# A change to a kernel

A Trainium2 kernel in Tile for eight cores. Each change is traced through the code before it is run; then its result is given, and at the end why.

## The inputs

From the reference program:

~~~python
D_MODEL = 1024
BATCH = 1
SEQ = 256
DEPTH = 1
GRID_W = 64
CTX_LEN = 256
HGRN_HEADS = 4
HGRN_DK = 128
HGRN_DV = 128
HGRN_W = HGRN_HEADS * HGRN_DK
GLA_HEADS = 4
GLA_DK = 64
GLA_DV = 128
GLA_WK = GLA_HEADS * GLA_DK
GLA_WV = GLA_HEADS * GLA_DV
GLA_GATE_RANK = 16
GLA_GATE_NORMALIZER = 16.0
CHUNK = 64
IN_SIZES = (HGRN_W, HGRN_W, HGRN_W, HGRN_W, HGRN_W,
            GLA_WK, GLA_WK, GLA_WV, GLA_GATE_RANK, GLA_GATE_RANK, GLA_WV,
            D_MODEL, D_MODEL)
IN_DIM = sum(IN_SIZES)
N_EXPERTS = 32
TOP_K = 4
D_EXPERT = 1024
SWIGLU_LIMIT = 7.0
SWIGLU_ALPHA = 1.702
MOE_BLOCK = 256
NORM_EPS = 1e-6
kernel_name = "hybrid_hgrn2_gla_moe_prefix_dit"
_drawn_inputs = setup_float32
def setup_float32(seed: int = 0) -> dict:
    key = jax.random.key(0)
    ks = jax.random.split(key, 27)
    nrm = lambda k, shape, s: jax.random.normal(k, shape, jnp.float32) * s
    gain = lambda k, shape: 1.0 + 0.02 * jax.random.normal(k, shape, jnp.float32)
    D, E, F = D_MODEL, N_EXPERTS, D_EXPERT
    return {
        "x": nrm(ks[0], (BATCH, SEQ, D), 1.0),
        "c": nrm(ks[1], (BATCH, D), 1.0),
        "ctx": nrm(ks[2], (BATCH, CTX_LEN, D), 1.0),
        "c_ctx": nrm(ks[3], (D,), 1.0),
        "w_ada": nrm(ks[4], (DEPTH, D, 6 * D), 0.5 * D ** -0.5),
        "b_ada": nrm(ks[5], (DEPTH, 6 * D), 0.01),
        "g_pre_mix": gain(ks[6], (DEPTH, D)),
        "g_post_mix": gain(ks[7], (DEPTH, D)),
        "g_pre_ffn": gain(ks[8], (DEPTH, D)),
        "g_post_ffn": gain(ks[9], (DEPTH, D)),
        "w_in": nrm(ks[10], (DEPTH, D, IN_DIM), D ** -0.5),
        "hgrn_lb": nrm(ks[11], (DEPTH + 1, 2, HGRN_W), 0.1),
        "hgrn_norm_w": gain(ks[12], (DEPTH, HGRN_DV)),
        "gla_gk_w2": nrm(ks[13], (DEPTH, 2, GLA_GATE_RANK, GLA_WK), GLA_GATE_RANK ** -0.5),
        "gla_gk_b": nrm(ks[14], (DEPTH, 2, GLA_WK), 0.1),
        "gla_norm_w": gain(ks[15], (DEPTH, GLA_DV)),
        "w_up_a": nrm(ks[16], (DEPTH, HGRN_W, D), HGRN_W ** -0.5),
        "w_up_b": nrm(ks[17], (DEPTH, GLA_WV, D), GLA_WV ** -0.5),
        "w_o": nrm(ks[18], (DEPTH, D, D), D ** -0.5),
        "w_router": nrm(ks[19], (DEPTH, D, E), D ** -0.5),
        "b_router": nrm(ks[20], (DEPTH, E), 0.01),
        "w_gate": nrm(ks[21], (DEPTH, E, D, F), D ** -0.5),
        "b_gate": nrm(ks[22], (DEPTH, E, F), 0.01),
        "w_up": nrm(ks[23], (DEPTH, E, D, F), D ** -0.5),
        "b_up": nrm(ks[24], (DEPTH, E, F), 0.01),
        "w_down": nrm(ks[25], (DEPTH, E, F, D), F ** -0.5),
        "b_down": nrm(ks[26], (DEPTH, E, D), 0.01),
    }
def setup_float32(seed=0):
    import zlib
    import numpy as np
    out = dict(_drawn_inputs(seed))
    spreads = {}
    factors = {'g_post_mix': 4.354,
     'g_post_ffn': 8.0,
     'hgrn_norm_w': 7.767,
     'gla_norm_w': 4.674,
     'b_router': 2.9,
     'b_gate': 8.0,
     'b_up': 8.0,
     'b_down': 8.0}
    for name, (base, spread) in spreads.items():
        noise = np.random.default_rng([zlib.crc32(name.encode()), seed]).standard_normal(out[name].shape)
        drawn = base * np.exp(spread * noise) if base else spread * noise
        out[name] = __import__('jax').numpy.asarray(drawn.astype(out[name].dtype))
    for name, factor in factors.items():
        out[name] = (out[name] * factor).astype(out[name].dtype)
    return out
def setup_inputs():
    return {k: jnp.asarray(v).astype(jnp.bfloat16) for k, v in setup_float32(0).items()}
~~~

## The kernel

This version passes the check below.

~~~python
import numpy as np
import concourse.bass as bass
import concourse.tile as tile
from concourse import mybir
F32 = mybir.dt.float32
F16 = mybir.dt.float16
BF = mybir.dt.bfloat16
U16 = mybir.dt.uint16
I32 = mybir.dt.int32
AF = mybir.ActivationFunctionType
OP = mybir.AluOpType
AX = mybir.AxisListType
P = 128
EPS = 1e-6
CAP = 128
GROUPS = [list(range(8))]
def input_shard_spec():
    k = ("core_a", "core_b", "hbm")
    e = (None, k, None, None)
    b = (None, k, None)
    return {
        "w_gate": e, "w_up": e, "w_down": e, "b_gate": b, "b_up": b, "b_down": b,
        "w_up_a": (None, None, k), "w_up_b": (None, None, k), "w_o": b,
    }
def _consts():
    p = np.arange(P)[:, None]
    q = np.arange(P)[None, :]
    f32 = [np.eye(P)]
    f32.append(((p // 64 == q // 64) & (p % 16 == q % 16)) * 1.0)
    f32 += [np.where(p < 64, 1.0, -1.0), np.where(p < 64, -1.0, 1.0), np.where(p < 64, 0.0, -1.0), np.where(p < 64, 1.0, 0.0)]
    f16 = [np.eye(P), (p < q) * 1.0, np.broadcast_to(q - 1000.0, (P, P))]
    for ql in range(2):
        f16.append((np.arange(32)[None, :] == ql * 16 + p % 16) * 1.0)
    f16.append(np.concatenate([np.repeat(np.eye(4), P, axis=1), np.zeros((P - 4, 4 * P))]))
    same = p // 64 == q // 64
    msk = [same & (p <= q)] * 4 + [same & (p >= q)] * 4
    cat = lambda l, d: np.ascontiguousarray(np.concatenate(l, axis=1).astype(d))
    return cat(f32, np.float32), cat(f16, np.float16), cat([m * 1 for m in msk], np.uint16)
class Arena:
    def __init__(self, pool, base, end):
        self.pool, self.at, self.end = pool, base, end
    def __call__(self, name, shape, dt, at=None):
        n = int(np.prod(shape[1:])) * SZ[dt]
        n = (n + 31) // 32 * 32
        if at is None:
            at = self.at
            self.at += n
        assert at + n <= self.end, (name, at, n, self.end)
        return self.pool.tile(shape, dt, name=name, tag=name, offset=at)
SZ = {F32: 4, F16: 2, BF: 2, U16: 2, I32: 4}
def kernel(tc, ins, outs):
    nc = tc.nc
    V, A, T, G, S = nc.vector, nc.scalar, nc.tensor, nc.gpsimd, nc.sync
    out = outs[0]
    t32, t16, tmk = _consts()
    ctab, ctab16, ctabm = nc.inline_tensor(t32, name="ctab"), nc.inline_tensor(t16, name="ctab16"), nc.inline_tensor(tmk, name="ctabm")
    SYNC = mybir.DependencyInfo(mybir.DependencyClass.Sync, mybir.DependencyReason.DATA)
    with tc.sbuf_pool(name="sb", bufs=1) as sb, tc.psum_pool(name="ps", bufs=1) as pp, tc.manual_schedule():
        SLOT = 16384
        NS = 10
        XB = NS * SLOT + 11 * 1024 + 512
        hi = Arena(sb, NS * SLOT, XB)
        xa = Arena(sb, XB, 212800)
        lo = Arena(sb, 5 * SLOT, 8 * SLOT)
        lo2 = Arena(sb, 8 * SLOT, NS * SLOT)
        pcount = [0]
        def ps(shape, dt, bank, name=None):
            pcount[0] += 1
            nm = name or f"ps{pcount[0]}"
            return pp.tile(shape, dt, name=nm, tag=nm, offset=bank * 2048)
        def after(ins_, dep):
            tc.add_manual_dep(ins_.ins, dep.ins.name, SYNC, reason="order")
        cc, blocks = [None], []
        def open_(outs_, n):
            blocks.append(tc.collective(replica_groups=GROUPS, shared_outs=[o[:] for o in outs_], sems=n))
            cc[0] = blocks[-1].__enter__()
        def close():
            blocks.pop().__exit__(None, None, None)
        ctb = hi("ctb", [P, 260], F32)
        idf, blk = ctb[:, 0:128], ctb[:, 128:256]
        s_, ns_, nb_, fm_ = (ctb[:, 256 + k : 257 + k] for k in range(4))
        cth = hi("cth", [P, 960], F16)
        idh, tri, iot = cth[:, 0:128], cth[:, 128:256], cth[:, 256:384]
        selR = [cth[:, 384 + 32 * k : 416 + 32 * k] for k in range(2)]
        sel4 = cth[0:4, 448:960].rearrange("p (e n) -> p e n", e=4)
        ones = hi("ones", [P, P], F32)
        oneh = hi("oneh", [P, P], F16)
        idb = hi("idb", [P, P], BF)
        epst = hi("epst", [P, 1], F32)
        vc = lo("vc", [16, P], BF)
        v1 = lo("v1", [56, P], BF)
        v2 = lo("v2", [P, P], BF)
        xt = lo("xt", [P, 4, 1024], BF)
        wada1 = lo("wada1", [P, 8, 256], BF)
        SCR = lo.at
        scr = lo("scr", [P, 1024], BF)
        scr2 = lo("scr2", [P, 1024], BF)
        dg = lo("dg", [P, 2, 4, P], F16)
        ma1 = hi("ma1", [P, 8, 4], F32)
        open_([ma1], 1)
        A.preload_act_table_set("natural_log_exp_and_others")
        pids = S.partition_id()
        pidg = G.partition_id()
        A.dma_start(out=vc[0:8, :], in_=ins["c"][0].rearrange("(k p) -> k p", p=P))
        A.dma_start(out=vc[8:16, :], in_=ins["c_ctx"].rearrange("(k p) -> k p", p=P))
        A.dma_start(out=ctb[:], in_=ctab[:, :])
        wav = ins["w_ada"][0].rearrange("(k p) f -> p k f", p=P)
        S.dma_start(out=wada1[:], in_=wav[:, :, bass.ds(pids * 256, 256)])
        A.dma_start(out=xt[:, 0:2, :], in_=ins["ctx"][0].rearrange("(t p) d -> p t d", p=P))
        S.dma_start(out=v1[8:56, :], in_=ins["b_ada"][0].rearrange("(k p) -> k p", p=P))
        S.dma_start(out=v1[0:8, :], in_=ins["g_pre_mix"][0].rearrange("(k p) -> k p", p=P))
        A.dma_start(out=xt[:, 2:4, :], in_=ins["x"][0].rearrange("(t p) d -> p t d", p=P))
        V.memset(epst[:], EPS)
        V.memset(v2[:], 0.0)
        wiv = ins["w_in"][0].rearrange("(k p) f -> p k f", p=P)
        def pair(dst, lo_, width, reg, n):
            return [S.dma_start(out=dst(d), in_=wiv[:, :, bass.ds(reg + (lo_ + d * width), n)]) for d in range(2)]
        wz = lo("wz", [P, 8, 2, 64], BF)
        wr = lo("wr", [P, 8, 32], BF)
        w2 = lo("w2", [32, P], BF)
        wg = lo("wg", [P, 8, 2, P], BF)
        wq = lo("wq", [P, 8, P], BF)
        wv = lo("wv", [P, 8, 2, 128], BF)
        wog = lo("wog", [P, 8, P], BF)
        wmg = lo("wmg", [P, 8, 2, 128], BF)
        wada2 = lo("wada2", [P, 8, 512], BF)
        G.memset(w2[:], 0.0)
        G.memset(wg[:], 0.0)
        V.memset(ones[:], 1.0)
        V.memset(oneh[:], 1.0)
        G.dma_start(out=w2[0:16, 0:32], in_=ins["gla_gk_w2"][0, 0][:, bass.ds(pidg * 32, 32)])
        G.dma_start(out=w2[16:32, 64:96], in_=ins["gla_gk_w2"][0, 1][:, bass.ds(pidg * 32, 32)])
        G.dma_start(out=v2[32:34, :].rearrange("l (d c) -> l d c", d=2), in_=ins["hgrn_lb"][:, :, bass.ds(pidg * 64, 64)])
        G.dma_start(
            out=v2[34:35, :].rearrange("l (d c) -> l d c", d=2)[:, :, 0:32],
            in_=ins["gla_gk_b"][0:1, :, bass.ds(pidg * 32, 32)],
        )
        HF = lo2.at
        hf = lo2("hf", [P, 8, 256], F32)
        hT = lo2("hT", [P, 8, 512], F16)
        hL = lo2("hL", [P, 8, 256], F16)
        V.tensor_copy(idb[:], idf)
        pc_ = ps([P, 16], BF, 0)
        T.transpose(pc_[:], vc[:], idb[0:16, 0:16])
        ce = hi("ce", [P, 16], F32)
        cf = hi("cf", [P, 16], F32)
        cT = hi("cT", [P, 2, 2, 8], F16)
        A.activation(ce[:], pc_[:], AF.Exp, scale=-1.0)
        V.tensor_scalar(ce[:], ce[:], 1.0, None, OP.add)
        V.reciprocal(ce[:], ce[:])
        V.tensor_tensor(cf[:], pc_[:], ce[:], OP.mult)
        V.tensor_copy(cT[:, 0].rearrange("p a k -> p (a k)"), cf[:])
        V.tensor_tensor(cT[:, 1].rearrange("p a k -> p (a k)"), cf[:], cT[:, 0].rearrange("p a k -> p (a k)"), OP.subtract)
        pm1 = ps([P, 2, 2, 2], F32, 1)
        for j in range(2):
            for k in range(8):
                T.matmul(pm1[:, j].rearrange("p h a -> p (h a)"), lhsT=wada1[:, k, j * 128 : (j + 1) * 128], rhs=cT[:, :, :, k].rearrange("p h a -> p (h a)"), start=k == 0, stop=k == 7)
        md1 = hi("md1", [P, 2, 2], F32)
        V.tensor_copy(md1[:], pm1[:, :, 0])
        V.tensor_tensor(md1[:], md1[:], pm1[:, :, 1], OP.add)
        def send(i, dst, src, **kw):
            return cc[0].remote_dma_broadcast_einops(kw.pop("view", dst), src, remote_sem=cc[0].sems[i], **kw)
        def recv(i, dst, inc):
            cc[0].wait_inc(cc[0].sems[i], inc, acquire=[dst])
        inc = send(0, ma1[:], md1[:].rearrange("p a b -> p (a b)"), repeat="R p f -> S p R f")
        trig1 = cc[0].last_trigger
        recv(0, ma1[:], inc)
        close()
        hp = pids // 2
        sp_ = pids % 2
        hpg = pidg // 2
        v1b = lo("v1b", [26, P], BF)
        mk = xa("mk", [P, 2, 4, P], U16)
        late = [S.dma_start(out=wr[:], in_=wiv[:, :, 3584:3616])]
        late += pair(lambda d: wz[:, :, d, :], 512, 512, pids * 64, 64)
        late += pair(lambda d: wv[:, :, d, :], 1536, 1536, hp * 128, 128)
        late += pair(lambda d: wg[:, :, d, 0:32], 2560, 256, pids * 32, 32)
        late += [S.dma_start(out=wq[:, :, 0:64], in_=wiv[:, :, bass.ds(pids * 64, 64)])]
        late += [S.dma_start(out=wada2[:], in_=wav[:, :, bass.ds(pids * 512 + 2048, 512)])]
        late += [S.dma_start(out=wog[:], in_=wiv[:, :, bass.ds(hp * 128 + sp_ * (3616 - 2048) + 2048, 128)])]
        late += pair(lambda d: wmg[:, :, d, :], 4128, 1024, pids * 128, 128)
        for d in late[:3]:
            after(d, trig1)
        G.dma_start(out=cth[:], in_=ctab16[:, :])
        G.dma_start(out=mk[:], in_=ctabm[:, :].rearrange("p (d c i) -> p d c i", d=2, c=4))
        for r, nm in ((0, "g_post_mix"), (8, "g_pre_ffn"), (16, "g_post_ffn")):
            G.dma_start(out=v1b[r : r + 8, :], in_=ins[nm][0].rearrange("(k p) -> k p", p=P))
        G.dma_start(out=v1b[24:25, :], in_=ins["hgrn_norm_w"][:, :])
        G.dma_start(out=v1b[25:26, :], in_=ins["gla_norm_w"][:, :])
        slots = []
        loads = []
        def load(e, m, at, paced=True):
            w = sb.tile([P, 8, 1024], BF, name=f"ew{len(slots)}", tag=f"ew{len(slots)}", offset=at)
            src = ins[("w_gate", "w_up", "w_down")[m]][0, e].rearrange("(k p) f -> p k f", p=P)
            for q in range(8):
                d = S.dma_start(out=w[:, q : q + 1, :], in_=src[:, q : q + 1, :])
                if paced:
                    after(d, loads[-4] if len(loads) >= 4 else late[8 + len(loads)])
                    loads.append(d)
            slots.append(w)
            return w
        xw = Arena(sb, 212800 - 7168, 212800)
        wup = xw("wup", [P, 8, 128], BF)
        wo = xw("wo", [P, 1024], BF)
        S.dma_start(out=wup[:, 0:4, :], in_=ins["w_up_a"][0].rearrange("(k p) f -> p k f", p=P))
        S.dma_start(out=wup[:, 4:8, :], in_=ins["w_up_b"][0].rearrange("(k p) f -> p k f", p=P))
        S.dma_start(out=wo[:], in_=ins["w_o"][0])
        xs = xw("xs", [P, 256], BF)
        for b in range(2):
            for q in range(4):
                S.dma_start(out=xs[b * 64 + q * 16 : b * 64 + q * 16 + 16, :], in_=ins["x"][0, bass.ds(pids * 16 + 128 * b, 16), q * 256 : q * 256 + 256])
        wrt = xw("wrt", [P, 8, 32], BF)
        S.dma_start(out=wrt[:], in_=ins["w_router"][0].rearrange("(k p) e -> p k e", p=P))
        brt = xw("brt", [32, 32], BF)
        S.dma_start(out=brt[:], in_=ins["b_router"][0:1, :].broadcast_to([32, 32]))
        ws = [load(i // 3, i % 3, i * SLOT) for i in range(5)]
        wrf = xw("wrf", [P, 8, 32], F32)
        ssq = hi("ssq", [P, 4], F32)
        rst = hi("rst", [P, 4], F32)
        for t in range(4):
            if t % 2 == 0:
                A.activation(scr[:], xt[:, t, :], AF.Square, accum_out=ssq[:, t : t + 1])
            else:
                V.scalar_tensor_tensor(scr2[:], xt[:, t, :], 1.0, xt[:, t, :], OP.mult, OP.mult, accum_out=ssq[:, t : t + 1])
        A.activation(rst[:], ssq[:], AF.Ln, scale=1.0 / 1024, bias=epst[:])
        A.activation(rst[:], rst[:], AF.Exp, scale=-0.5)
        for t in range(4):
            V.tensor_scalar(dg[:, 0, t, :], idf, rst[:, t : t + 1], None, OP.mult)
        for t in range(4):
            V.scalar_tensor_tensor(dg[:, 1, t, :], idf, rst[:, t : t + 1], dg[:, 0, t, :], OP.mult, OP.subtract)
        pv1 = ps([P, 56], BF, 2)
        T.transpose(pv1[:], v1[:], idb[0:56, 0:56])
        vec1 = hi("vec1", [P, 56], F32)
        V.tensor_copy(vec1[:], pv1[:])
        bada = vec1[:, 8:56]
        pv2 = ps([P, P], BF, 3)
        T.transpose(pv2[:], v2[:], idb[:])
        vec2 = hi("vec2", [P, 3], F32)
        V.tensor_copy(vec2[:], pv2[:, 32:35])
        ab = hi("ab", [P, 2, 2, 8], F32)
        t1 = hi("t1", [P, 2, 8], F32)
        mav = ma1[:].rearrange("p r (j w) -> p w (r j)", j=2)
        V.tensor_tensor(ab[:, 1], mav[:, :, 0:8], bada[:, 0:8].unsqueeze(1).broadcast_to([P, 2, 8]), OP.add)
        V.tensor_tensor(t1[:], mav[:, :, 8:16], bada[:, 8:16].unsqueeze(1).broadcast_to([P, 2, 8]), OP.add)
        V.scalar_tensor_tensor(ab[:, 0], t1[:], 1.0, vec1[:, 0:8].unsqueeze(1).broadcast_to([P, 2, 8]), OP.add, OP.mult)
        G.tensor_copy(wg[:, :, :, 64:96], wg[:, :, :, 0:32])
        G.tensor_copy(wq[:, :, 64:128], wq[:, :, 0:64])
        for k in range(8):
            pt = ps([P, 512], F32, (k + 4) % 8)
            for t in (2, 3, 0, 1):
                for l_ in range(2):
                    T.matmul(pt[:, t * 128 : (t + 1) * 128], lhsT=xt[:, t, k * 128 : (k + 1) * 128], rhs=dg[:, l_, t, :], start=l_ == 0, stop=l_ == 1)
            A.activation(hf[:, k, :], pt[:, 256:512], AF.Identity, scale=ab[:, 0, 0, k : k + 1], bias=ab[:, 1, 0, k : k + 1])
            V.tensor_scalar(hT[:, k, 0:256], pt[:, 0:256], ab[:, 0, 1, k : k + 1], ab[:, 1, 1, k : k + 1], OP.mult, OP.add)
            V.tensor_copy(hT[:, k, 256:512], hf[:, k, :])
        for k in range(0, 8, 2):
            G.tensor_tensor(hL[:, k : k + 2, :], hf[:, k : k + 2, :], hT[:, k : k + 2, 256:512], OP.subtract)
        ma2 = hi("ma2", [P, 8, 4], F32)
        gsn = lo2("gsn", [P, 8, 2, 16], F32)
        grc = lo2("grc", [P, 8, 32], F32)
        orc = lo2("orc", [P, 8, 64], F32)
        open_([ma2, grc, orc], 3)
        lb = hi("lb", [P, 4], F32)
        V.tensor_tensor(lb[:, 0:1], vec2[:, 1:2], vec2[:, 0:1], OP.subtract)
        A.activation(lb[:, 0:1], lb[:, 0:1], AF.Exp)
        V.tensor_scalar(lb[:, 0:1], lb[:, 0:1], 1.0, None, OP.add)
        V.reciprocal(lb[:, 1:2], lb[:, 0:1])
        V.tensor_scalar(lb[:, 2:3], lb[:, 1:2], -1.0, 1.0, OP.mult, OP.add)
        V.tensor_scalar(lb[:, 3:4], lb[:, 1:2], 1.0, None, OP.subtract)
        lb0, oml, nom = lb[:, 1:2], lb[:, 2:3], lb[:, 3:4]
        gkb = vec2[:, 2:3]
        ngkb = hi("ngkb", [P, 1], F32)
        V.tensor_scalar(ngkb[:], gkb, -1.0, None, OP.mult)
        def proj(psl, w, movs):
            n = 8 * len(movs)
            for i in range(n):
                T.matmul(psl, lhsT=w(i % 8), rhs=movs[i // 8](i % 8), start=i == 0, stop=i == n - 1)
        allt = lambda k: hT[:, k, :]
        xtok = lambda k: hT[:, k, 256:512]
        xlow = lambda k: hL[:, k, :]
        vsb = xa("vsb", [P, 4, 256], F16)
        def proj_v(half):
            pv = ps([P, 2, 256], F32, 5 + half)
            for t2 in range(2):
                t = half * 2 + t2
                n = 16 if half else 8
                for i in range(n):
                    st = hL[:, i % 8, t2 * 128 : (t2 + 1) * 128] if i >= 8 else hT[:, i, t * 128 : (t + 1) * 128]
                    T.matmul(pv[:, t2, :], lhsT=st, rhs=wv[:, i % 8].rearrange("p d c -> p (d c)"), start=i == 0, stop=i == n - 1)
            return pv
        pr = ps([32, 512], F32, 1)
        pz = ps([P, 512], F32, 0)
        for k in range(8):
            T.matmul(pr[:], lhsT=wr[:, k, :], rhs=allt(k), start=k == 0, stop=k == 7)
            T.matmul(pz[:], lhsT=wz[:, k].rearrange("p d c -> p (d c)"), rhs=allt(k), start=k == 0, stop=k == 7)
        rT = lo("rT", [32, 512], F16, at=SCR)
        A.copy(rT[:], pr[:])
        pgk = ps([P, 512], F32, 2)
        proj(pgk[:], lambda k: wg[:, k, 1, :], [allt])
        pgg = ps([P, 512], F32, 3)
        T.matmul(pgg[:], lhsT=w2[:], rhs=rT[:], start=True, stop=True)
        pq = ps([P, 2, 256], F32, 4)
        proj(pq[:, 0, :], lambda k: wq[:, k, :], [xtok, xlow])
        proj(pq[:, 1, :], lambda k: wg[:, k, 0, :], [xtok, xlow])
        pv0 = proj_v(0)
        pv1_ = proj_v(1)
        ws.append(load(1, 2, 5 * SLOT))
        pm2 = ps([P, 4, 2], F32, 7)
        for j in range(4):
            for k in range(8):
                T.matmul(pm2[:, j], lhsT=wada2[:, k, j * 128 : (j + 1) * 128], rhs=cT[:, :, 0, k], start=k == 0, stop=k == 7)
        G_ = xa("G_", [P, 2, 512], F32)
        CU = xa("CU", [P, 2, 512], F32)
        KEY = xa("KEY", [P, 2, 512], F32)
        QT = xa("QT", [P, 2, 256], F32)
        EA = xa.at
        ea, eb, la, tn = (xa(n, [P, 512], F32) for n in ("ea", "eb", "la", "tn"))
        one512 = xa("one512", [P, 512], BF)
        V.memset(one512[:], 1.0)
        AA = G_
        A.activation(ea[:], pz[:], AF.Exp, scale=-1.0)
        A.activation(eb[:], pgg[:], AF.Exp, scale=-1.0, bias=ngkb[:])
        V.tensor_scalar(ea[:], ea[:], 1e30, None, OP.min)
        V.tensor_scalar(eb[:], eb[:], 1e30, None, OP.min)
        A.activation(la[:], ea[:], AF.Ln, bias=1.0)
        A.activation(ea[:], ea[:], AF.Ln, scale=lb0, bias=1.0)
        A.activation(eb[:], eb[:], AF.Ln, bias=1.0)
        V.tensor_scalar(tn[:], pgg[:], gkb, 1.0 / 16, OP.add, OP.mult)
        V.tensor_tensor(G_[:, 0, :], ea[:], la[:], OP.subtract)
        A.activation(la[:], la[:], AF.Exp, scale=-1.0)
        G.tensor_scalar(KEY[:, 0, :], la[:], nom, oml, OP.mult, OP.add)
        V.tensor_tensor_scan(CU[:, 0, :], one512[:], G_[:, 0, :], 0.0, OP.mult, OP.add)
        V.scalar_tensor_tensor(AA[:, 0], G_[:, 0], nb_, CU[:, 0], OP.mult, OP.add)
        V.scalar_tensor_tensor(G_[:, 1, :], eb[:], -1.0 / 16, tn[:], OP.mult, OP.min)
        V.tensor_tensor_scan(CU[:, 1, :], one512[:], G_[:, 1, :], 0.0, OP.mult, OP.add)
        V.scalar_tensor_tensor(AA[:, 1], G_[:, 1], nb_, CU[:, 1], OP.mult, OP.add)
        A.copy(KEY[:, 1, :], pgk[:])
        A.copy(QT[:, 0, :], pq[:, 0, :])
        A.mul(QT[:, 1, :], pq[:, 1, :], 0.125)
        W4D = [P, 2, 4, 64]
        v4 = lambda ap: ap.rearrange("p u (c t) -> p u c t", c=4)
        bc = lambda r: r[:].unsqueeze(3).broadcast_to(W4D)
        midc = hi("midc", [P, 2, 4], F32)
        RM = xa.at
        rm = xa("rm", [P, 2, 256], F32)
        V.tensor_copy(midc[:], AA[:, :, 256 + 32 : 512 : 64])
        V.tensor_tensor(v4(rm[:]), v4(AA[:, :, 256:512]), bc(midc), OP.subtract)
        V.tensor_scalar(rm[:], rm[:], 80.0, -80.0, OP.min, OP.max)
        BD = hi("BD", [P, 2, 5], F32)
        G.tensor_copy(BD[:], CU[:, :, 255:512:64])
        RS = hi("RS", [P, 2, 4], F32)
        RE = hi("RE", [P, 2, 4], F32)
        bE = hi("bE", [P, 2], F32)
        G.tensor_scalar(bE[:], BD[:, :, 0], fm_, None, OP.mult)
        for dst, l_ in ((RE, 1), (RS, 0)):
            G.tensor_copy(dst[0:64], BD[0:64, :, l_ : l_ + 4])
            G.tensor_copy(dst[64:128], BD[64:128, :, 1 - l_ : 5 - l_])
        XS = hi("XS", [P, 2, 4], F32)
        XE = hi("XE", [P, 2, 4], F32)
        DC = hi("DC", [P, 2, 4], F32)
        G.tensor_tensor(XE[:], midc[:], RE[:], OP.subtract)
        G.tensor_tensor(XS[:], midc[:], RS[:], OP.subtract)
        G.tensor_tensor(DC[:], BD[:, :, 1:5], BD[:, :, 0:4], OP.subtract)
        hq = Arena(sb, HF, HF + 8192)
        kdc = hq("kdc", [P, 2, 256], F32)
        kct = hq("kct", [P, 2, 256], F16)
        qA = hq("qA", [P, 2, 256], F32)
        kA = hq("kA", [P, 2, 256], F32)
        qS = hq("qS", [P, 2, 256], F16)
        kE = lo2("kE", [P, 2, 256], F16)
        for u in range(2):
            A.activation(kdc[:, u, :], AA[:, u, 0:256], AF.Exp, scale=ns_, bias=bE[:, u : u + 1])
        A.activation(kA[:], rm[:], AF.Exp, scale=ns_)
        A.activation(XE[:], XE[:], AF.Exp, scale=ns_)
        A.activation(qA[:], rm[:], AF.Exp, scale=s_)
        A.activation(XS[:], XS[:], AF.Exp, scale=s_)
        A.activation(DC[:], DC[:], AF.Exp)
        A.copy(vsb[:, 0:2, :], pv0[:])
        A.copy(vsb[:, 2:4, :], pv1_[:])
        V.tensor_tensor(kA[:], kA[:], KEY[:, :, 256:512], OP.mult)
        V.tensor_tensor(v4(kE[:]), v4(kA[:]), bc(XE), OP.mult)
        V.tensor_tensor(qA[:], qA[:], QT[:], OP.mult)
        G.tensor_tensor(kct[:], kdc[:], KEY[:, :, 0:256], OP.mult)
        G.tensor_tensor(v4(qS[:]), v4(qA[:]), bc(XS), OP.mult)
        md2 = hi("md2", [P, 4], F32)
        V.tensor_copy(md2[:], pm2[:, :, 0])
        V.tensor_tensor(md2[:], md2[:], pm2[:, :, 1], OP.add)
        pkt = [ps([P, 4, P], F16, 2), ps([P, 4, P], F16, 7)]
        kT = lo2("kT", [P, 8, P], F16)
        sm = lo2("sm", [P, 2, 4, P], F16)
        G.memset(sm[:], 0.0)
        inc = send(0, ma2[:], md2[:], repeat="R p f -> S p R f")
        recv(0, ma2[:], inc)
        G.tensor_copy(wrf[:], wrt[:])
        pss = [ps([P, 2, 2, P], F32, d) for d in range(2)]
        def turn(i, src):
            for u in range(2):
                for t in range(2):
                    T.transpose(pkt[i][:, u * 2 + t, :], src[:, u, t * 128 : (t + 1) * 128], idh)
            A.copy(kT[:, 4 - 4 * i : 8 - 4 * i], pkt[i][:])
        turn(1, kct)
        turn(0, kE)
        pkv = [ps([P, 2, 2, P], F32, 4 + par) for par in range(2)]
        for u in range(2):
            for t in range(2):
                for par in range(2):
                    r = slice(par * 64, par * 64 + 64)
                    T.matmul(pkv[par][:, u, t, :], lhsT=kT[r, 4 + u * 2 + t, :], rhs=vsb[r, 2 + t, u * 128 : (u + 1) * 128], start=True, stop=True)
        psc = ps([P, 2, P], F32, 3)
        for u in range(2):
            for t in range(2):
                T.matmul(psc[:, u, :], lhsT=kT[:, u * 2 + t, :], rhs=vsb[:, t, u * 128 : (u + 1) * 128], start=t == 0, stop=t == 1)
        for d in range(2):
            for u in range(2):
                for t in range(2):
                    r = slice(d * 64, d * 64 + 64)
                    cs = slice(t * 128, t * 128 + 128)
                    T.matmul(pss[d][:, u, t, :], lhsT=kA[r, u, cs], rhs=qA[r, u, cs], start=True, stop=True)
        pg1 = ps([P, 256], F32, 2, name="pg1")
        proj(pg1[:], lambda k: wog[:, k, :], [xtok, xlow])
        ST = lo2("ST", [P, 2, 4, P], F16)
        V.tensor_copy(ST[0:64, :, 0, :], psc[0:64])
        V.tensor_copy(ST[64:128, :, 3, :], psc[64:128])
        for step in range(3):
            for u in range(2):
                c = step
                V.scalar_tensor_tensor(
                    ST[0:64, u, c + 1, :], ST[0:64, u, c, :], DC[0:64, u, c : c + 1], pkv[c % 2][0:64, u, c // 2, :], OP.mult, OP.add
                )
                c = 3 - step
                V.scalar_tensor_tensor(
                    ST[64:128, u, c - 1, :], ST[64:128, u, c, :], DC[64:128, u, c : c + 1], pkv[c % 2][64:128, u, c // 2, :], OP.mult, OP.add
                )
            if step < 2:
                V.copy_predicated(sm[:, step], mk[:, step], pss[step][:].rearrange("p u t i -> p (u t) i"))
        po = ps([P, 2, 256], F32, 6)
        osn = xa("osn", [P, 8, 2, 2, 16], F32, at=RM)
        gv4 = lambda ap: ap.rearrange("p (b s t) -> p s b t", b=2, s=8)
        for u in range(2):
            for t in range(2):
                o_ = po[:, u, t * 128 : (t + 1) * 128]
                vv_ = vsb[:, 2 + t, u * 128 : (u + 1) * 128]
                T.matmul(o_, lhsT=vv_, rhs=sm[:, 0, u * 2 + t, :], start=True, stop=False)
                T.matmul(o_, lhsT=vv_, rhs=sm[:, 1, u * 2 + t, :], start=False, stop=True)
                for c2 in range(2):
                    c = t * 2 + c2
                    T.matmul(
                        po[:, u, c * 64 : c * 64 + 64], lhsT=ST[:, u, c, :], rhs=qS[:, u, c * 64 : c * 64 + 64], start=False, stop=True,
                        skip_group_check=True,
                    )
        ge = xa("ge", [P, 3, 256], F32, at=EA)
        def sig(dst, src):
            A.activation(dst, src, AF.Exp, scale=-1.0)
            A.activation(dst, dst, AF.Ln, bias=1.0)
            A.activation(dst, dst, AF.Exp, scale=-1.0)
        sig(ge[:, 2, :], pg1[:])
        V.tensor_tensor(gsn[:], gv4(ge[:, 2, :]), gv4(pg1[:]), OP.mult)
        inc1 = send(1, grc[:], gsn[:].rearrange("p s b t -> p s (b t)"), rearrange="R p S f -> S p R f")
        V.tensor_copy(osn[:, :, 0], gv4(po[:, 0, :]))
        A.copy(osn[:, :, 1], gv4(po[:, 1, :]))
        inc = send(2, orc[:], osn[:].rearrange("p s u b t -> p s (u b t)"), rearrange="R p S f -> S p R f")
        recv(1, grc[:], inc1)
        recv(2, orc[:], inc)
        close()
        pg0 = ps([P, 2, 256], F32, 0)
        for d in range(2):
            proj(pg0[:, d, :], lambda k: wmg[:, k, d, :], [xtok])
        sig(ge[:, 0:2, :], pg0[:])
        sgT = ge[:, 0:2, :]
        xm = Arena(sb, XB + 4096, 212800)
        b4 = xm("b4", [P, 3, 1024], BF)
        selb = xm("selb", [P, 4, P], BF)
        V.memset(b4[:], 0.0)
        for i, nm in enumerate(("b_gate", "b_up", "b_down")):
            A.dma_start(out=b4[0:4, i, :], in_=ins[nm][0])
        G.tensor_copy(selb[:].rearrange("p e n -> p (e n)"), cth[:, 448:960])
        pv3 = ps([P, 26], BF, 3)
        T.transpose(pv3[:], v1b[:], idb[0:26, 0:26])
        vec3 = hi("vec3", [P, 26], F32)
        V.tensor_copy(vec3[:], pv3[:])
        ws.append(load(2, 0, 6 * SLOT))
        ws.append(load(2, 1, 7 * SLOT))
        mo = hi("mo", [P, 32], F32)
        V.tensor_tensor(mo[:], ma2[:].rearrange("p r f -> p (r f)"), bada[:, 16:48], OP.add)
        vv = hi("vv", [P, 4, 2, 4], F32)
        qh = lambda ap: ap.rearrange("p (q h) -> p h q", h=2)
        V.tensor_tensor(vv[:, 0], qh(mo[:, 0:8]), qh(vec3[:, 0:8]), OP.mult)
        V.scalar_tensor_tensor(vv[:, 1], qh(mo[:, 16:24]), 1.0, qh(vec3[:, 8:16]), OP.add, OP.mult)
        V.tensor_copy(vv[:, 2], qh(mo[:, 8:16]))
        V.tensor_tensor(vv[:, 3], qh(mo[:, 24:32]), qh(vec3[:, 16:24]), OP.mult)
        vlh = xa("vlh", [P, 8, 2, 4, 16], F32, at=EA + 4096)
        for b in range(2):
            V.tensor_copy(vlh[:, :, b], vv[:].rearrange("p v h q -> p (v h) q").unsqueeze(3).broadcast_to([P, 8, 4, 16]))
        vbc = hi("vbc", [P, 4, 256], F32)
        gt1g, sc2g, sh2, gt2g = (vbc[:, i, :] for i in range(4))
        mx = Arena(sb, HF, HF + 20 * 1024)
        mx2 = Arena(sb, HF + 24 * 1024, HF + 31 * 1024)
        roA = mx("roA", [P, 8, 256], F16)
        mrc = mx("mrc", [P, 2, 1024], F16)
        open_([roA, mrc], 2)
        ov = orc[:].rearrange("p (h s) (u t) -> p h s u t", s=2, u=2)
        om = mx("om", [P, 2, 4, 32], F32)
        for u in range(2):
            V.tensor_tensor(om[:, u], ov[:, :, 0, u, :], ov[:, :, 1, u, :], OP.add)
        osq = mx("osq", [P, 256], F32)
        omf = om[:].rearrange("p u h t -> p (u h t)")
        A.activation(osq[:], omf, AF.Square)
        pss_ = ps([P, 256], F32, 0)
        T.matmul(pss_[:], lhsT=ones[:], rhs=osq[:], start=True, stop=True)
        rr = mx("rr", [P, 256], F32)
        A.activation(rr[:], pss_[:], AF.Ln, scale=1.0 / 128, bias=epst[:])
        A.activation(rr[:], rr[:], AF.Exp, scale=-0.5)
        gv = grc[:].rearrange("p (h u) t -> p u h t", u=2)
        for u in range(2):
            V.scalar_tensor_tensor(om[:, u], om[:, u], vec3[:, 24 + u : 25 + u], gv[:, u], OP.mult, OP.mult)
        ro = mx("ro", [P, 256], F16)
        V.tensor_tensor(ro[:], omf, rr[:], OP.mult)
        recv(0, roA[:], send(0, roA[:], ro[:], repeat="R p f -> S p R f"))
        py = ps([P, 2, 256], F32, 1)
        for u in range(2):
            for h in range(4):
                i = u * 4 + h
                T.matmul(
                    py[:, u, :].rearrange("p (b r t) -> p r b t", b=2, r=8), lhsT=wup[:, i, :],
                    rhs=roA[:, :, i * 32 : i * 32 + 32].rearrange("p r (b t) -> p r b t", b=2), start=h == 0, stop=h == 3,
                )
        pvv = [ps([P, 4, 128], F32, 2), ps([P, 4, 128], F32, 3)]
        for i in range(8):
            T.matmul(pvv[i // 4][:, i % 4, :], lhsT=vlh[:, i].rearrange("p b q t -> p (b q t)"), rhs=idf, start=True, stop=True)
        yg = mx("yg", [P, 2, 256], F32)
        V.tensor_tensor(yg[:], sgT, py[:], OP.mult)
        zT = mx("zT", [P, 256], F16)
        V.tensor_tensor(zT[:], yg[:, 0], yg[:, 1], OP.add)
        msn = mx("msn", [P, 2, 1024], F16)
        for b in range(2):
            for h in range(2):
                pm = ps([P, 512], F32, 4 + b * 2 + h)
                T.matmul(pm[:], lhsT=zT[:, b * 128 : (b + 1) * 128], rhs=wo[:, h * 512 : (h + 1) * 512], start=True, stop=True)
                (V.tensor_copy if h else A.copy)(msn[:, b, h * 512 : (h + 1) * 512], pm[:])
        def reduce8(dst_bank, i, src, dst):
            recv(i, dst[:], send(i, dst[:], src[:], rearrange="R (S t) b f -> S (R t) b f"))
            pr_ = ps([P, 256], F32, dst_bank)
            for j in range(4):
                b, qh = j // 2, j % 2
                for ql in range(2):
                    q = qh * 2 + ql
                    T.matmul(pr_[32 * j : 32 * j + 32, :], lhsT=selR[ql], rhs=dst[:, b, q * 256 : q * 256 + 256], start=ql == 0, stop=ql == 1)
            return pr_
        def rstd(src, name, bank, arena):
            sq = arena(name + "q", [P, 256], F32)
            ss = arena(name + "s", [P, 1], F32)
            A.activation(sq[:], src, AF.Square, accum_out=ss[:])
            p_ = ps([P, 1], F32, bank)
            T.matmul(p_[:], lhsT=blk, rhs=ss[:], start=True, stop=True)
            r_ = arena(name + "r", [P, 1], F32)
            A.activation(r_[:], p_[:], AF.Ln, scale=1.0 / 1024, bias=epst[:])
            A.activation(r_[:], r_[:], AF.Exp, scale=-0.5)
            return r_[:]
        for i in range(2):
            A.copy(vbc[:, 2 * i : 2 * i + 2, :].rearrange("p v f -> p (v f)"), pvv[i][:].rearrange("p a f -> p (a f)"))
        pmr = reduce8(6, 1, msn, mrc)
        close()
        htok = xm("htok", [P, 2, 1024], F16, at=XB)
        Wm = xm("Wm", [P, 2, 4], F32)
        open_([htok, Wm], 2)
        r1 = rstd(pmr[:], "r1", 7, mx2)
        mg = mx2("mg", [P, 256], F32)
        V.tensor_tensor(mg[:], pmr[:], gt1g, OP.mult)
        x1 = hi("x1", [P, 256], F32)
        V.scalar_tensor_tensor(x1[:], mg[:], r1, xs[:], OP.mult, OP.add)
        r2 = rstd(x1[:], "r2", 0, mx2)
        V.tensor_tensor(mg[:], x1[:], sc2g, OP.mult)
        h2 = mx2("h2", [P, 256], F32)
        V.scalar_tensor_tensor(h2[:], mg[:], r2, sh2, OP.mult, OP.add)
        h2h = mx2("h2h", [P, 256], F16)
        A.copy(h2h[:], h2[:])
        inch = send(
            0, htok[:], h2h[:].rearrange_multi_partition("(c t) f -> c t f", t=16), view=htok[:].rearrange("p b (q f) -> p (b q) f", q=4),
            repeat="R c t f -> S (R t) c f",
        )
        pht = ps([P, 2, P], F32, 1)
        for c in range(2):
            T.transpose(pht[:, c, :], h2[:, c * 128 : (c + 1) * 128], idf)
        hTr = mx2("hTr", [P, 2, 4, 2, 16], F32)
        for c in range(2):
            (V.tensor_copy if c else A.copy)(hTr[:, c].rearrange("p q b t -> p b q t"), pht[:, c].rearrange("p (b q t) -> p b q t", b=2, q=4))
        plg = ps([32, 32], F32, 2)
        for k in range(8):
            q, c = k // 2, k % 2
            T.matmul(
                plg[:], lhsT=hTr[:, c, q].rearrange("p b t -> p (b t)"), rhs=wrf[:, k, :], start=k == 0, stop=k == 7
            )
        lg = mx2("lg", [32, 32], F32)
        V.tensor_tensor(lg[:], plg[:], brt[:], OP.add)
        m8 = mx2("m8", [32, 8], F32)
        V.max(m8[:], lg[:])
        nm = mx2("nm", [32, 1], F32)
        V.tensor_scalar(nm[:], m8[:, 0:1], -1.0, None, OP.mult)
        ex = mx2("ex", [32, 32], F32)
        A.activation(ex[:], lg[:], AF.Exp, bias=nm[:])
        wts = mx2("wts", [32, 32], F32)
        sm_ = mx2("sm_", [32, 1], F32)
        V.scalar_tensor_tensor(wts[:], lg[:], m8[:, 3:4], ex[:], OP.is_ge, OP.mult, accum_out=sm_[:])
        V.reciprocal(sm_[:], sm_[:])
        V.tensor_scalar(wts[:], wts[:], sm_[:], None, OP.mult)
        incw = send(1, Wm[:], wts[:].rearrange_multi_partition("(b t) e -> b t e", b=2), rearrange="R b t (S e) -> S (R t) b e")
        pA = [ps([P, 4, CAP], F32, 4 + i, name=f"pA{i}") for i in range(2)]
        pgu = [ps([P, 2, 2, CAP], F32, 6 + i, name=f"pgu{i}") for i in range(2)]
        for p_ in pgu:
            V.memset(p_[:], 0.0)
        recv(0, htok[:], inch)
        recv(1, Wm[:], incw)
        close()
        ws += [load(i // 3, i % 3, (i % NS) * SLOT) for i in range(8, 12)]
        Wh = xm("Wh", [P, 2, 4], F16)
        M = xm("M", [P, 2, 4], F16)
        V.tensor_scalar(M[:], Wm[:], 0.0, None, OP.is_gt)
        ppos = ps([P, 3, 4], F32, 3)
        T.matmul(ppos[:, 2, :], lhsT=oneh[:], rhs=M[:, 0, :], start=True, stop=False)
        T.matmul(ppos[:, 2, :], lhsT=oneh[:], rhs=M[:, 1, :], start=False, stop=True)
        T.matmul(ppos[:, 0, :], lhsT=tri, rhs=M[:, 0, :], start=True, stop=True)
        T.matmul(ppos[:, 1, :], lhsT=tri, rhs=M[:, 1, :], start=True, stop=False)
        T.matmul(ppos[:, 1, :], lhsT=oneh[:], rhs=M[:, 0, :], start=False, stop=True)
        cnt = xm("cnt", [1, 8], I32)
        cmx = xm("cmx", [1, 1], F32)
        pos = xm("pos", [P, 2, 4], F32)
        Sx = xm("Sx", [P, 4, 2, CAP], BF)
        V.tensor_scalar(cnt[:, 0:4], ppos[0:1, 2, :], 1.0, float(CAP), OP.max, OP.min)
        V.scalar_tensor_tensor(pos[:], M[:], -1000.0, ppos[:, 0:2, :], OP.mult, OP.add)
        def places(e):
            for b in range(2):
                V.tensor_scalar(Sx[:, e, b, :], iot, pos[:, b, e : e + 1], None, OP.is_equal)
        places(0)
        V.tensor_reduce(cmx[:], ppos[0:1, 2, :], AX.X, OP.max)
        V.tensor_copy(cnt[:, 4:5], cmx[:])
        V.tensor_copy(Wh[:], Wm[:])
        for e in range(1, 4):
            places(e)
        regs = {}
        def count(e):
            n_e = T.value_load(cnt[0:1, e : e + 1], min_val=1, max_val=CAP)
            regs[e] = T.shape_register(e)
            T.move_shape([regs[e]], [[(1, n_e)]])
        SGMAX = float(1.0 / (1.0 + np.exp(-1.702 * 7.0)))
        xg = [xm(f"xg{i}", [P, 8, CAP], BF) for i in range(4)]
        Px = xm("Px", [P, 4, 2, P], BF)
        act = [xm(f"act{i}", [P, 8, CAP], BF) for i in range(2)]
        yT = xm("yT", [P, 8, CAP], F16)
        yw = [xm("yw0", [P, 1024], F16)]
        wn = xm("wn", [P, 4], F32)
        tmp = [[xm(f"{v}{i}", [P, 2, CAP], F16) for v in ("gm", "uc", "sg", "tt")] for i in range(2)]
        flat = lambda p_: p_[:].rearrange("p a n -> p (a n)")
        def gather(e, pg):
            for h in range(2):
                for k in range(4):
                    for b in range(2):
                        d0 = (h * 4 + k) * 128
                        T.matmul(pg[h][:, k, :], lhsT=htok[:, b, d0 : d0 + 128], rhs=Sx[:, e, b, :], start=b == 0, stop=b == 1)
                (V.tensor_copy if h else A.copy)(xg[e][:, h * 4 : h * 4 + 4, :], pg[h][:])
        def weights(es, pw):
            for e in es:
                for b in range(2):
                    T.matmul(pw[:, e : e + 1], lhsT=Sx[:, e, b, :], rhs=Wh[:, b, e : e + 1], start=b == 0, stop=b == 1)
            V.tensor_copy(wn[:, es[0] : es[-1] + 1], pw[:, es[0] : es[-1] + 1])
        def lists(es, pt_):
            for e in es:
                for b in range(2):
                    T.matmul(pt_[:, (e - es[0]) * 2 + b, :], lhsT=Sx[:, e, b, :], rhs=idh, start=True, stop=True)
            A.copy(Px[:, es[0] : es[-1] + 1].rearrange("p e b n -> p (e b) n"), pt_[:, 0 : 2 * len(es)])
        def gate_up(e, fp, sh):
            pg = pgu[fp % 2]
            wj = ws[e * 3 : e * 3 + 2]
            for f2 in range(2):
                fs = slice((fp * 2 + f2) * 128, (fp * 2 + f2 + 1) * 128)
                for j in range(2):
                    T.matmul(sh(pg[:, j, f2, :]), lhsT=b4[:, j, fs], rhs=sh(selb[:, e, :]), start=True, stop=False)
                    for k in range(8):
                        T.matmul(sh(pg[:, j, f2, :]), lhsT=wj[j][:, k, fs], rhs=sh(xg[e][:, k, :]), start=False, stop=k == 7)
            gm, uc, sg, tt = tmp[fp % 2]
            A.activation(sg[:], pg[:, 0], AF.Sigmoid, scale=1.702)
            V.tensor_scalar(gm[:], pg[:, 0], 7.0, None, OP.min)
            V.tensor_scalar(uc[:], pg[:, 1], 7.0, -7.0, OP.min, OP.max)
            V.scalar_tensor_tensor(tt[:], uc[:], 1.0, gm[:], OP.add, OP.mult)
            V.scalar_tensor_tensor(act[e % 2][:, fp * 2 : fp * 2 + 2, :], sg[:], SGMAX, tt[:], OP.min, OP.mult)
        def evac_y(e):
            y = yw[e % 2]
            A.activation(y[:, 0:512], flat(pA[0]), AF.Copy, scale=wn[:, e : e + 1])
            V.tensor_scalar(y[:, 512:1024], flat(pA[1]), wn[:, e : e + 1], None, OP.mult)
        def down_T(e, sh):
            wd = ws[e * 3 + 2]
            for d in range(8):
                o_ = sh(pA[d // 4][:, d % 4, :])
                T.matmul(o_, lhsT=b4[:, 2, d * 128 : d * 128 + 128], rhs=sh(selb[:, e, :]), start=True, stop=False)
                for f in range(8):
                    T.matmul(o_, lhsT=wd[:, f, d * 128 : d * 128 + 128], rhs=sh(act[e % 2][:, f, :]), start=False, stop=f == 7)
            A.copy(yT[:, 0:4, :], pA[0][:])
            V.tensor_copy(yT[:, 4:8, :], pA[1][:])
        def turn_y(e):
            for d in range(8):
                T.matmul(pA[d // 4][:, d % 4, :], lhsT=yT[:, d, :], rhs=idh, start=True, stop=True)
            evac_y(e)
        def down(e):
            wd = ws[e * 3 + 2]
            for h in range(2):
                T.matmul(flat(pA[h]), lhsT=sel4[:, e, :], rhs=b4[0:4, 2, h * 512 : (h + 1) * 512], start=True, stop=False)
            for f in range(8):
                for h in range(2):
                    T.matmul(flat(pA[h]), lhsT=act[e % 2][:, f, :], rhs=wd[:, f, h * 512 : (h + 1) * 512], start=False, stop=f == 7)
            evac_y(e)
        pac = []
        def combine(e, first):
            for h in range(2):
                for b in range(2):
                    T.matmul(
                        pac[b * 2 + h][:], lhsT=Px[:, e, b, :], rhs=yw[e % 2][:, h * 512 : (h + 1) * 512], start=first, stop=True,
                        skip_group_check=True,
                    )
        dyn = lambda e: (lambda ap: ap.shape_from_register(regs[e]))
        pG = [ps([P, 4, CAP], F32, i, name=f"pG{i}") for i in range(2)]
        gather(0, pG)
        gather(1, pA)
        count(0)
        gate_up(0, 0, dyn(0))
        gather(2, pG)
        gate_up(0, 1, dyn(0))
        gather(3, pA)
        count(1)
        gate_up(0, 2, dyn(0))
        weights(range(4), ps([P, 4], F32, 3)[:])
        lists([0, 1], ps([P, 4, P], F32, 2)[:])
        gate_up(0, 3, dyn(0))
        lists([2, 3], ps([P, 4, P], F32, 1)[:])
        count(2)
        gate_up(1, 0, dyn(1))
        gate_up(1, 1, dyn(1))
        down_T(0, dyn(0))
        count(3)
        over = nc.values_load(cnt[0:1, 4:5], min_val=0, max_val=256)
        gate_up(1, 2, dyn(1))
        gate_up(1, 3, dyn(1))
        turn_y(0)
        fin = Arena(sb, 2 * SLOT, 4 * SLOT)
        yw.append(fin("yw1", [P, 1024], F16))
        pac += [ps([P, 512], F32, i, name=f"pac{i}") for i in range(4)]
        gate_up(2, 0, dyn(2))
        gate_up(2, 1, dyn(2))
        combine(0, True)
        down_T(1, dyn(1))
        gate_up(2, 2, dyn(2))
        gate_up(2, 3, dyn(2))
        turn_y(1)
        frc = fin("frc", [P, 2, 1024], F16)
        oall = fin("oall", [P, 2, 1024], BF)
        fsn = fin("fsn", [P, 2, 1024], F16)
        down_T(2, dyn(2))
        combine(1, False)
        turn_y(2)
        gate_up(3, 0, dyn(3))
        combine(2, False)
        for fp in range(1, 4):
            gate_up(3, fp, dyn(3))
        down(3)
        combine(3, False)
        def evac_f():
            for b in range(2):
                for h in range(2):
                    (V.tensor_copy if h else A.copy)(fsn[:, b, h * 512 : (h + 1) * 512], pac[b * 2 + h][:])
        evac_f()
        with tc.If(over > CAP, preferred_fallthrough_block=False):
            same = lambda ap: ap
            V.tensor_scalar(pos[:], pos[:], float(-CAP), None, OP.add)
            for e in range(4):
                places(e)
            for e in range(4):
                gather(e, pA)
                for m in range(3):
                    ws[e * 3 + m] = load(e, m, (4 + m) * SLOT, False)
                for fp in range(4):
                    gate_up(e, fp, same)
                weights([e], flat(pA[0]))
                lists([e], pA[1][:])
                down(e)
                combine(e, False)
            evac_f()
        A.preload_act_table_set("natural_log_exp_and_others")
        open_([frc, oall], 2)
        pfr = reduce8(4, 0, fsn, frc)
        r3 = rstd(pfr[:], "r3", 5, fin)
        fo = fin("fo", [P, 256], F32)
        V.tensor_tensor(fo[:], pfr[:], gt2g, OP.mult)
        fob = fin("fob", [P, 256], BF)
        V.scalar_tensor_tensor(fob[:], fo[:], r3, x1[:], OP.mult, OP.add)
        inc = send(
            1, oall[:], fob[:].rearrange_multi_partition("(c t) f -> c t f", t=16), view=oall[:].rearrange("p b (q f) -> p (b q) f", q=4),
            repeat="R c t f -> S (R t) c f",
        )
        recv(1, oall[:], inc)
        close()
        S.dma_start(out=out[0, 0:128, :], in_=oall[:, 0, :])
        A.dma_start(out=out[0, 128:256, :], in_=oall[:, 1, :])
~~~

## The check

Each version is built for the chip and then run in the instruction-level simulator with its race detector on. The run must end, and the outputs must be finite and agree with the reference within bounds. A version can fail by a data race, a semaphore race, a deadlock, NaN or inf, wrong values, a read of memory that it has not written, or a refusal by the build. The simulator fills memory that was never written with NaN and refuses most reads of bytes that still belong to an earlier tile. Tile gives a tile its slot at its first write; tiles of one tag take their slots in the order in which the code first writes them, while other ready work may be reordered; a deadlock over slots is found when the kernel is built. The race detector takes semaphore waits and drains, with what follows from them, as order. Queue order serves between TensorE's matmuls and transposes, except in the row-tile case below; on another engine it does not order a compute instruction's write after an earlier compute instruction's read, whatever the distance. It also counts as data races, when nothing orders them, two engines on one PSUM bank and 32-partition quadrant, reads included; two matmuls from different row tiles of one tiling mode into one bank and quadrant; and two Pool instructions in which different Q7 cores both read or both write the same 16 partitions, the cores being counted from each operand's start partition. A wait on an engine's compute instruction covers its earlier compute instructions. Most reads of SBUF or PSUM bytes last written under another tensor's name are refused, padding included.

## Change 1, to the kernel above

~~~diff
--- before.py
+++ after.py
@@ -31,7 +31,7 @@
     f16 = [np.eye(P), (p < q) * 1.0, np.broadcast_to(q - 1000.0, (P, P))]
     for ql in range(2):
         f16.append((np.arange(32)[None, :] == ql * 16 + p % 16) * 1.0)
-    f16.append(np.concatenate([np.repeat(np.eye(4), P, axis=1), np.zeros((P - 4, 4 * P))]))
+    f16.append(np.concatenate([np.repeat(np.eye(4), P, axis=1), np.zeros((28, 4 * P)), np.ones((1, 4 * P)), np.zeros((P - 33, 4 * P))]))
     same = p // 64 == q // 64
     msk = [same & (p <= q)] * 4 + [same & (p >= q)] * 4
     cat = lambda l, d: np.ascontiguousarray(np.concatenate(l, axis=1).astype(d))
@@ -471,6 +471,7 @@
         b4 = xm("b4", [P, 3, 1024], BF)
         selb = xm("selb", [P, 4, P], BF)
         V.memset(b4[:], 0.0)
+        V.memset(b4[32:33, 1, :], 1.0)
         for i, nm in enumerate(("b_gate", "b_up", "b_down")):
             A.dma_start(out=b4[0:4, i, :], in_=ins[nm][0])
         G.tensor_copy(selb[:].rearrange("p e n -> p (e n)"), cth[:, 448:960])
@@ -636,11 +637,15 @@
         V.tensor_copy(Wh[:], Wm[:])
         for e in range(1, 4):
             places(e)
-        regs = {}
+        regs, vregs, aregs = {}, {}, {}
         def count(e):
             n_e = T.value_load(cnt[0:1, e : e + 1], min_val=1, max_val=CAP)
             regs[e] = T.shape_register(e)
             T.move_shape([regs[e]], [[(1, n_e)]])
+            for eng, rg in ((V, vregs), (A, aregs)):
+                m_e = eng.value_load(cnt[0:1, e : e + 1], min_val=1, max_val=CAP)
+                rg[e] = eng.shape_register(e)
+                eng.move_shape([rg[e]], [[(1, m_e), (CAP, 2)]])
         SGMAX = float(1.0 / (1.0 + np.exp(-1.702 * 7.0)))
         xg = [xm(f"xg{i}", [P, 8, CAP], BF) for i in range(4)]
         Px = xm("Px", [P, 4, 2, P], BF)
@@ -648,7 +653,9 @@
         yT = xm("yT", [P, 8, CAP], F16)
         yw = [xm("yw0", [P, 1024], F16)]
         wn = xm("wn", [P, 4], F32)
-        tmp = [[xm(f"{v}{i}", [P, 2, CAP], F16) for v in ("gm", "uc", "sg", "tt")] for i in range(2)]
+        tmp = [xm(f"tmp{i}", [P, 4, 2, CAP], F16) for i in range(2)]
+        for t_ in tmp:
+            G.memset(t_[:], 0.0)
         flat = lambda p_: p_[:].rearrange("p a n -> p (a n)")
         def gather(e, pg):
             for h in range(2):
@@ -667,6 +674,11 @@
                 for b in range(2):
                     T.matmul(pt_[:, (e - es[0]) * 2 + b, :], lhsT=Sx[:, e, b, :], rhs=idh, start=True, stop=True)
             A.copy(Px[:, es[0] : es[-1] + 1].rearrange("p e b n -> p (e b) n"), pt_[:, 0 : 2 * len(es)])
+        same = lambda ap: ap
+        later = []
+        def flush():
+            while later:
+                later.pop(0)()
         def gate_up(e, fp, sh):
             pg = pgu[fp % 2]
             wj = ws[e * 3 : e * 3 + 2]
@@ -676,12 +688,21 @@
                     T.matmul(sh(pg[:, j, f2, :]), lhsT=b4[:, j, fs], rhs=sh(selb[:, e, :]), start=True, stop=False)
                     for k in range(8):
                         T.matmul(sh(pg[:, j, f2, :]), lhsT=wj[j][:, k, fs], rhs=sh(xg[e][:, k, :]), start=False, stop=k == 7)
-            gm, uc, sg, tt = tmp[fp % 2]
-            A.activation(sg[:], pg[:, 0], AF.Sigmoid, scale=1.702)
-            V.tensor_scalar(gm[:], pg[:, 0], 7.0, None, OP.min)
-            V.tensor_scalar(uc[:], pg[:, 1], 7.0, -7.0, OP.min, OP.max)
-            V.scalar_tensor_tensor(tt[:], uc[:], 1.0, gm[:], OP.add, OP.mult)
-            V.scalar_tensor_tensor(act[e % 2][:, fp * 2 : fp * 2 + 2, :], sg[:], SGMAX, tt[:], OP.min, OP.mult)
+            gm, uc, sg, tt = (tmp[fp % 2][:, i] for i in range(4))
+            va, vv_ = (lambda ap: ap.shape_from_register(aregs[e])), (lambda ap: ap.shape_from_register(vregs[e]))
+            if sh is same:
+                va = vv_ = same
+            A.activation(va(sg), va(pg[:, 0]), AF.Sigmoid, scale=1.702)
+            V.tensor_scalar(vv_(gm), vv_(pg[:, 0]), 7.0, None, OP.min)
+            V.tensor_scalar(vv_(uc), vv_(pg[:, 1]), 8.0, -6.0, OP.min, OP.max)
+            if e < 3 and sh is not same:
+                G.tensor_tensor(tt, uc, gm, OP.mult)
+            else:
+                V.tensor_tensor(tt, uc, gm, OP.mult)
+            flush()
+            later.append(lambda: V.scalar_tensor_tensor(act[e % 2][:, fp * 2 : fp * 2 + 2, :], sg, SGMAX, tt, OP.min, OP.mult))
+            if sh is same or fp == 3 or e == 3:
+                flush()
         def evac_y(e):
             y = yw[e % 2]
             A.activation(y[:, 0:512], flat(pA[0]), AF.Copy, scale=wn[:, e : e + 1])
@@ -767,7 +788,6 @@
                     (V.tensor_copy if h else A.copy)(fsn[:, b, h * 512 : (h + 1) * 512], pac[b * 2 + h][:])
         evac_f()
         with tc.If(over > CAP, preferred_fallthrough_block=False):
-            same = lambda ap: ap
             V.tensor_scalar(pos[:], pos[:], float(-CAP), None, OP.add)
             for e in range(4):
                 places(e)
~~~

### Trace

1. Hunks in order.
 - `_consts`: row 32 of the last F16 block (`cth` columns 448:960) becomes ones.
 - `V.memset(b4[32:33, 1, :], 1.0)`: one row of `b4`, plane 1.
 - `count`: adds `value_load`, `shape_register(e)` and `move_shape` on V and A with shape `[(1, m_e), (CAP, 2)]`.
 - `tmp`: eight `[P,2,CAP]` tiles become two `[P,4,2,CAP]`, zeroed by G.
 - `same` moves up; `later` and `flush` are new.
 - `gate_up`: dynamic shapes for sg, gm and uc; clip 8/-6; product on G for e<3; the `act` write is deferred.

2. Constant shape. Rows: 4 + 28 + 1 + (128-33=95) = 128. Width is still 512, and 384+64+512 = 960 matches `cth`. `sel4` reads `cth[0:4, ...]`, untouched. `selb` copies all 128 partitions, so `selb[32, e, n] = 1` for every e.

3. Does the ones row leak into other sums? The bias matmul contracts `b4[:, j, fs]` with `selb[:, e, :]`. Row 32 of `b4` is 0 in plane 0 (`V.memset(b4[:], 0.0)`), 1 in plane 1, 0 in plane 2. So gate adds 0, up adds 1, and `down_T` with `b4[:, 2, ...]` adds 0. `down` uses `b4[0:4, 2]`. The DMAs write rows 0:4 only, so row 32 survives. Start partition 32 is a quadrant start. The value 1.0 is exact in bf16. The leak is excluded by the planes.

4. Algebra. Earlier: `tt = (clip(u,-7,7)+1)*min(g,7)`. Now PSUM holds u+1 and `8.0, -6.0, OP.min, OP.max` gives clip(u+1,-6,8) = clip(u,-7,7)+1, then times gm. The same function; only the fp16 rounding of uc moves, which is small. The overflow branch uses the same `b4` and `selb`, hence the same result.

5. Space. `tmp` was 8×512 = 4096 bytes and is 2×2048 = 4096. In bytes: xm starts at 175616+4096 = 179712. b4 6144, selb 1024, six 32-byte tiles 192, Sx 2048, xg 8192, Px 2048, act 4096, yT 2048, yw0 2048, wn 32 and tmp 4096 sum to 31968, ending at 211680, below 212800. `htok` is placed explicitly at XB. It fits.

6. Aliasing. tmp0 begins at 207584 and lies over the end of `wup`, and over `wo`; tmp1 lies over the end of `wo`, `xs`, `wrt`, `brt` and part of `wrf`. Could the G memset destroy them while live? Their last readers (`py`, `pm`, `x1`, the copy into `wrf`, the `lg` add, `plg`) are all written earlier in program order, and Tile makes the new tile's first write wait for the old one's accessors. None of those readers waits on anything after the memset, so no cycle forms. No later line reads those names.

7. Dynamic shapes. For `pg[:, 0]` ([P,2,CAP], step CAP then 1) and `tmp[..][:, i]` (the same steps in elements) one register fits both F32 and F16, since steps count elements. For n_e = 40 it names columns 0..39 of both halves; for n_e = 128, all. Swapping dimension order would visit the same set in the same order on both sides. Counts are bounded by `OP.max`/`OP.min` to 1..128. Whether V and A accept shape registers as T does is not in printed lines; the Trainium skill's SBUF page gives any operand as a start address plus step and count pairs, with no engine singled out.

8. Columns n_e..127 of tmp: are they read unwritten? `tt` reads full uc and gm; `act` reads full sg. `G.memset(t_[:], 0.0)` covers all four planes, under the same tile name. On first use the tail is 0; later it is a stale finite sigmoid or clipped value from a previous expert. So tail `act` is finite. For e<3 the down matmul takes only n_e columns. `down(3)` takes all 128, giving finite rows above n_e; `wn` there is 0 and `Px` rows are 0, because no `Sx` column matches a place ≥ the count. No NaN, no value change.

9. Registers before use. `count(0)` precedes `gate_up(0,0)`, `count(1)` precedes `gate_up(1,0)`, and `count(2)` and `count(3)` likewise. `cnt[:, 0:4]` has one V writer before all loads, and Tile orders the loads after it. In the If branch `sh is same` replaces both lambdas, so no register is used; `same` is the kernel-scope object in both places.

10. Deferral. Each `gate_up` call owns its e, fp, sg and tt, so the lambda binds correctly.
 - (0,0): flush empty, append.
 - (0,1): writes tmp[1], flushes act of fp 0 from tmp[0], appends fp 1.
 - (0,2): A, V and G overwrite tmp[0] after that flush in program order.
 - (0,3): flushes fp 2, appends, flushes fp 3.
 So act[0] is complete before `down_T(0)`. (2,0) and (2,1) write act[0] after `down_T(0)`. (3,0) flushes at once because e == 3; it comes after `down_T(1)`, so its write of act[1] follows `down_T(1)`. Nothing remains for the If branch.

11. Deadlock between V and G? V order at fp: gm, uc, then act(fp-1), which needs G's tt(fp-1), which needs V's uc(fp-1), issued earlier. G has no wait on a later V item; its overwrite of tt waits for act(fp-2), already flushed. No cycle.

12. Races. G touches SBUF F16 only (`tt, uc, gm`), which is legal with no PSUM operand. All G operands start at partition 0, so each Q7 core keeps its own 16 partitions. A and V both read bank 6 or 7 (`pg`); the PSUM page warns that reads against reads collide too, and Tile serializes a same-bank pair of two engines within a tensor. The partial write of sg comes after the memset, and the full read in act comes after A's write, so the zeros are ordered through it.

13. Weighing. No fault has been reached. The riskiest new access is the full read of sg, uc and gm after count-limited writes; `G.memset(t_[:], 0.0)` closes it. The residual risk is builder support for two-dimension shape registers on V and A. The forecast is a pass.

Verdict before the run: it passes the check (chance of passing: 79 in 100).

### Result

The version passed the check.

## Why change 1 passed

A near version read memory that it had not written, or went out of bounds:

~~~text
concourse.bass_interp.WorkerFailure: Worker process crashed during simulation: 1 (exit code 1), 2 (exit code 1), 3 (exit code 1), 4 (exit code 1), 5 (exit code 1), 6 (exit code 1), 7 (exit code 1), 8 (exit code 1)
Worker 1 raised RuntimeError: Attempt to read data for sbuf tensor uc0_1026 (id: 153) accessed memory that's potentially conflicting with
- wo_211 (line 49, id: 40)
(The other workers' errors are in this exception's `raised`, and on stderr.)
~~~

From that version to this one:

~~~diff
--- before.py
+++ after.py
@@ -654,5 +654,7 @@
         yw = [xm("yw0", [P, 1024], F16)]
         wn = xm("wn", [P, 4], F32)
-        tmp = [[xm(f"{v}{i}", [P, 2, CAP], F16) for v in ("gm", "uc", "sg", "tt")] for i in range(2)]
+        tmp = [xm(f"tmp{i}", [P, 4, 2, CAP], F16) for i in range(2)]
+        for t_ in tmp:
+            G.memset(t_[:], 0.0)
         flat = lambda p_: p_[:].rearrange("p a n -> p (a n)")
         def gather(e, pg):
@@ -687,17 +689,17 @@
                     for k in range(8):
                         T.matmul(sh(pg[:, j, f2, :]), lhsT=wj[j][:, k, fs], rhs=sh(xg[e][:, k, :]), start=False, stop=k == 7)
-            gm, uc, sg, tt = tmp[fp % 2]
+            gm, uc, sg, tt = (tmp[fp % 2][:, i] for i in range(4))
             va, vv_ = (lambda ap: ap.shape_from_register(aregs[e])), (lambda ap: ap.shape_from_register(vregs[e]))
             if sh is same:
                 va = vv_ = same
-            A.activation(va(sg[:]), va(pg[:, 0]), AF.Sigmoid, scale=1.702)
-            V.tensor_scalar(vv_(gm[:]), vv_(pg[:, 0]), 7.0, None, OP.min)
-            V.tensor_scalar(vv_(uc[:]), vv_(pg[:, 1]), 8.0, -6.0, OP.min, OP.max)
+            A.activation(va(sg), va(pg[:, 0]), AF.Sigmoid, scale=1.702)
+            V.tensor_scalar(vv_(gm), vv_(pg[:, 0]), 7.0, None, OP.min)
+            V.tensor_scalar(vv_(uc), vv_(pg[:, 1]), 8.0, -6.0, OP.min, OP.max)
             if e < 3 and sh is not same:
-                G.tensor_tensor(tt[:], uc[:], gm[:], OP.mult)
+                G.tensor_tensor(tt, uc, gm, OP.mult)
             else:
-                V.tensor_tensor(tt[:], uc[:], gm[:], OP.mult)
+                V.tensor_tensor(tt, uc, gm, OP.mult)
             flush()
-            later.append(lambda: V.scalar_tensor_tensor(act[e % 2][:, fp * 2 : fp * 2 + 2, :], sg[:], SGMAX, tt[:], OP.min, OP.mult))
+            later.append(lambda: V.scalar_tensor_tensor(act[e % 2][:, fp * 2 : fp * 2 + 2, :], sg, SGMAX, tt, OP.min, OP.mult))
             if sh is same or fp == 3 or e == 3:
                 flush()
~~~

The riskiest place is the full-width reading of buffers that are now written only up to the expert's count. `vv_(uc)`, `vv_(gm)` and `va(sg)` write columns 0 to n_e-1 of each half, while `G.tensor_tensor(tt, uc, gm, OP.mult)` and the deferred `act` line read all 128.

`G.memset(t_[:], 0.0)` closes this. It writes every byte of each `tmp{i}` tile before the first partial write, so the tail belongs to that tile and holds 0 on first use and finite leftovers later.

The near version kept eight separate tiles, with no memset and the same count-limited writes. Its run stopped on a read of `uc0_1026` over bytes still held by `wo_211`. Counted from `xm`, `uc0` would start at 208096, and `wo` covers 207680 to 209728, so `uc0`'s unwritten tail lay on old `wo` weights. Likely the reader is the product on G, the first full read of `uc`.

The rule comes from the check and the message: most reads of bytes that still belong to an earlier tile are refused, this one among them. The old values would have been finite weights; their effect on a chip was not run. In the kernel before the change, full-width `uc[:]` writes covered every byte read.

The trace in hindsight. The forecast was right. Step 8 decided it: it asked whether columns n_e to 127 are read unwritten and closed on the memset. Step 6 holds in its addresses: "tmp0 begins at 207584 and lies over the end of `wup`, and over `wo`; tmp1 lies over the end of `wo`". The start is right, `wo` ends at 205632+2048+2048 = 209728, and tmp0 ends at 207584+2048 = 209632, so tmp1 covers the last 96 bytes of `wo`, as said; the address sum in step 5 also holds (211680). The result settles the doubt left in steps 7 and 13, whether two-dimension shape registers build and run on V and A; that rested on builder behaviour not printed.

To carry over. When writes into a reused SBUF region become count-limited while later reads stay full-width, check that one full write under the same tile name comes before the first such read.
